# A change to a kernel

A Trainium2 kernel in Tile. Each change is traced through the code before it is run; then its result is given, and at the end why.

## The inputs

From the reference program:

~~~python
D_MODEL = 1024
BATCH = 1
SEQ = 1024
DEPTH = 2
N_MIXERS = 2
N_A_LAYERS = (DEPTH + 1) // 2
N_B_LAYERS = DEPTH // 2
RMS_EPS = 1e-6
LRU_WIDTH = D_MODEL
LRU_HEADS = 4
LRU_BLOCK = LRU_WIDTH // LRU_HEADS
CONV_WIDTH = 4
LRU_C = 8.0
RWKV_HEAD = 64
RWKV_HEADS = D_MODEL // RWKV_HEAD
DECAY_LORA = 64
AAA_LORA = 64
GATE_LORA = 128
RWKV_GN_EPS = 64e-5
MEM_LEN = 256
MEM_HEADS = 4
MEM_HEAD_DIM = D_MODEL // MEM_HEADS
D_FF = 4 * D_MODEL
kernel_name = "hybrid_rglru_rwkv7_memxattn"
~~~

The reference program's inputs, by name, type and shape:

~~~text
x: float32 [1, 1024, 1024]
mem: float32 [1, 256, 1024]
ln_gains: float32 [2, 6, 1024]
mem_norm: float32 [1024]
a_conv_w: float32 [1, 4, 1024]
a_conv_b: float32 [1, 1024]
a_w_in: float32 [1, 1024, 2048]
a_b_in: float32 [1, 2048]
a_gate_w: float32 [1, 2, 4, 256, 256]
a_gate_b: float32 [1, 2, 4, 256]
a_lambda: float32 [1, 1024]
a_w_out: float32 [1, 1024, 1024]
a_b_out: float32 [1, 1024]
b_mu: float32 [1, 6, 1024]
b_w_rkv: float32 [1, 3, 1024, 1024]
b_w0: float32 [1, 1024]
b_w1: float32 [1, 1024, 64]
b_w2: float32 [1, 64, 1024]
b_a0: float32 [1, 1024]
b_a1: float32 [1, 1024, 64]
b_a2: float32 [1, 64, 1024]
b_g1: float32 [1, 1024, 128]
b_g2: float32 [1, 128, 1024]
b_k_k: float32 [1, 1024]
b_k_a: float32 [1, 1024]
b_r_k: float32 [1, 16, 64]
b_gn_g: float32 [1, 1024]
b_gn_b: float32 [1, 1024]
b_w_o: float32 [1, 1024, 1024]
c_w_q: float32 [2, 1024, 1024]
c_w_kv: float32 [2, 1024, 2048]
c_w_o: float32 [2, 1024, 1024]
m_w_up: float32 [2, 1024, 4096]
m_w_down: float32 [2, 4096, 1024]
~~~

## The kernel

This version passes the check below. Parts that the changes do not touch are left out, as marked.

~~~python
from contextlib import ExitStack
import concourse.bass as bass
import concourse.tile as tile
from concourse import mybir
from concourse.masks import make_identity
F32 = mybir.dt.float32
F32R = mybir.dt.float32r
AF = mybir.ActivationFunctionType
ALU = mybir.AluOpType
AX = mybir.AxisListType
PSUM = bass.MemoryType.PSUM
DRAM = bass.MemoryType.DRAM
BUFS = {"u": 38, "wr": 4}
D = 1024
KT = 8
# ... lines 16 to 25 left out
class Net:
    def __init__(self, ctx, tc, I, plan=None):
        self.rec = plan is None
        self.plan = [] if self.rec else plan
        self.taken = self.loaded = self.split_done = 0
        self.raws, self.parts = {}, {}
        self.depth = 2
        self.I = I
# ... lines 34 to 40 left out
        self.up = ctx.enter_context(tc.tile_pool(name="up", bufs=1))
        self.zp = ctx.enter_context(tc.tile_pool(name="zp", bufs=1))
        self.sp = ctx.enter_context(tc.tile_pool(name="sp", bufs=24))
# ... lines 44 to 47 left out
        self.ident = self.const([128, 128], "ident")
        if not self.rec:
            make_identity(nc, self.ident)
        self.nhalf = self.const([128, 16], "nhalf")
        nc.gpsimd.memset(self.nhalf, -0.5)
        self.cols()
    def nm(self, s):
        self.n += 1
        return f"{s}{self.n}"
    def const(self, shape, name):
# ... lines 58 to 65 stand in the diff
        return self.sp.tile([128, 4], F32, name=self.nm("s"), tag="s")[:, :n]
    def psum_layout(self, two, one):
        if self.rec:
            self.pp = self.pq = Nothing()
            return
        if self.pstack is not None:
            self.pstack.close()
        self.pstack = self.ctx.enter_context(ExitStack())
        pool = lambda n, b: self.pstack.enter_context(self.tc.tile_pool(name=self.nm(n), bufs=b, space=PSUM))
        self.pp = pool("pp", two)
        self.pq = pool("pq", one) if one else None
    def psum(self):
        return self.pp.tile([128, 1024], F32, name=self.nm("p"), tag="p")
    def bank(self):
        return self.pq.tile([128, 512], F32, name=self.nm("q"), tag="q")
    def dram(self, shape):
        n = self.nm("d")
        return self.dp.tile(shape, F32, name=n, tag=n)
    def cols(self):
        nc, I = self.nc, self.I
        rows = []
        def add(name, ap, n):
            rows.append((name, ap.rearrange("a (k p) -> (a k) p", p=128), n * 8))
        add("ln", I["ln_gains"].rearrange("l g d -> (l g) d"), 12)
        add("mem_norm", I["mem_norm"].rearrange("(a d) -> a d", a=1), 1)
        add("conv_w", I["a_conv_w"][0], 4)
        add("conv_b", I["a_conv_b"], 1)
        add("b_in", I["a_b_in"].rearrange("a (b d) -> (a b) d", d=1024), 2)
        add("gate_b", I["a_gate_b"].rearrange("a g h d -> (a g) (h d)"), 2)
        add("lam", I["a_lambda"], 1)
        add("mu", I["b_mu"][0], 6)
        add("w0", I["b_w0"], 1)
        add("a0", I["b_a0"], 1)
# ... lines 99 to 104 stand in the diff
        pos = 0
        batch = []
        start = 0
        def flush():
            nonlocal batch, start
            t = self.unit()
# ... lines 111 to 114 left out
            p = self.psum()
            nc.tensor.transpose(p[:, :o], t[:o, 0:128], self.ident[:o, :o])
            nc.vector.tensor_copy(self.colt[:, start:start + o], p[:, :o])
            start += o
            batch = []
        for name, ap, n in rows:
            if sum(b[1] for b in batch) + n > 128:
                flush()
            batch.append((ap, n))
            self.coli[name] = pos
            pos += n
        flush()
    def col(self, name, k):
        i = self.coli[name] + k
        return self.colt[:, i:i + 1]
    def colv(self, name, n=8):
        i = self.coli[name]
        return self.colt[:, i:i + n]
    def bcast(self, row):
        t = self.unit()
        self.nc.sync.dma_start(t, row.partition_broadcast(128))
        return t
    def split(self, src, h=None, l=None, view=None):
        h = self.unit(F32R) if h is None else h
        l = self.unit(F32R) if l is None else l
        hv, lv = (h, l) if view is None else (view(h), view(l))
        self.nc.scalar.copy(hv, src)
        self.nc.vector.tensor_sub(lv, src, hv)
        return h, l
    def load(self, desc):
        kind, w = desc[0], desc[1]
        raw = self.unit(tag="wr")
        dma = self.nc.sync.dma_start
        if kind == "f":
            dma(raw.rearrange("p (k f) -> p k f", f=128), w.rearrange("(k p) f -> p k f", p=128))
        elif kind == "k":
            n = 128 // len(w)
            for i, r in enumerate(w):
                dma(raw[i * n:i * n + n], r)
        elif kind == "g":
            for g in range(2):
                dma(raw[:, g * 512:g * 512 + 512].rearrange("p (k j) -> p k j", k=2),
                    w[g].rearrange("(k p) j -> p k j", p=128))
        elif kind == "h":
            dma(raw.rearrange("p (k f) -> p k f", f=512), w.rearrange("(k p) f -> p k f", p=128))
        return raw
    def take(self, desc):
        if self.rec:
            self.plan.append(desc)
            return Nothing(), Nothing()
        i = self.taken
        assert self.plan[i][0] == desc[0], (self.plan[i], desc)
        self.taken += 1
        n = len(self.plan)
        while self.loaded < min(n, i + 1 + self.depth + BUFS["wr"] - 1):
            self.raws[self.loaded] = self.load(self.plan[self.loaded])
            self.loaded += 1
            self.advance(i)
        self.advance(i)
        return self.parts.pop(i)
# ... lines 175 to 183 left out
    def mm3(self, o, a, b, first, last):
        ah, al = a
        bh, bl = b
        mm = self.nc.tensor.matmul
        mm(o, ah, bh, start=first, stop=False)
        mm(o, ah, bl, start=False, stop=False)
        mm(o, al, bh, start=False, stop=last)
    def rstd(self, src, junk, n=D, eps=EPS):
        nc = self.nc
        ss = self.small(1)
        nc.scalar.activation(junk, src, AF.Square, accum_out=ss)
# ... lines 195 to 204 left out
    def half(self, n=512):
# ... lines 206 to 208 left out
        at = lambda t, k: t[k // m][:, (k % m) * n:(k % m) * n + n]
        return [(at(h, k), at(l, k)) for k in range(KT)]
    def transpose_in(self, xs, g, raw=None):
        nc = self.nc
        n = 128 * len(xs)
        dst = self.half(n)
# ... lines 215 to 227 left out
    def fphase(self, w, fs, x, evac):
        for i in range(0, len(fs), 2):
            pair = fs[i:i + 2]
            ws = [self.wf(w, f) for f in pair]
            ps = [self.psum() for _ in pair]
            for hf in range(2):
                for (wh, wl), p in zip(ws, ps):
                    for k in range(KT):
                        ks = slice(k * 128, k * 128 + 128)
                        s = slice(hf * 512, hf * 512 + 512)
                        self.mm3(p[:, s], (wh[:, ks], wl[:, ks]), x[hf][k],
                                 k == 0, k == KT - 1)
            for f, p in zip(pair, ps):
                evac(f, p)
    def tphase(self, rows, z, post):
# ... lines 243 to 247 left out
        ws = [self.wk(r) for r in rows]
        zsplit(1)
        for tt in range(8):
# ... lines 251 to 253 left out
            for k in range(KT):
                ks = slice(k * 128, k * 128 + 128)
                wh, wl = ws[k]
# ... lines 257 to 260 left out
    def tail(self, grow, xsrc, xdst, nextg, raw=None, last=False):
        nc = self.nc
        gb = self.bcast(grow)
        st = {"xs": []}
        xt = []
        rawt = None if raw is None else self.halves(raw)
        def post(tt, src):
# ... lines 268 to 281 left out
    def head(self, x, g, raw=None):
        xt = []
        rawt = None if raw is None else self.halves(raw)
        for hf in range(2):
# ... lines 286 to 300 left out
        nc.scalar.activation(a, a, AF.Exp, scale=-1.0)
# ... lines 302 to 307 left out
    def rglru(self, xt, post):
        nc, I = self.nc, self.I
# ... lines 310 to 326 left out
        def g_head(hd):
            wh, wl = self.take(("g", I["a_gate_w"][0, :, hd]))
            for j in range(2):
                k = 2 * hd + j
                t = []
                for g in range(2):
                    p = self.psum()
                    for hf in range(2):
                        s = slice(hf * 512, hf * 512 + 512)
                        for i in range(2):
                            o = (g * 2 + i) * 256 + j * 128
                            _, ch, cl = conv[2 * hd + i]
# ... lines 339 to 380 left out
    def memkv(self, layer):
        nc, I = self.nc, self.I
# ... lines 383 to 390 left out
        for q in range(2):
            p = self.psum()
            for f in range(4):
                wh, wl = self.wf(w, q * 4 + f)
# ... lines 395 to 398 left out
        ps = [self.psum() for _ in range(2)]
        for k in range(KT):
            wh, wl = self.wk(w[k * 128:k * 128 + 128, 1024:2048])
# ... lines 402 to 406 left out
        vt = [self.split(p) for p in ps]
        return kt, vt
    def xattn(self, layer, xt, post):
        nc, I = self.nc, self.I
# ... lines 411 to 414 left out
        kt, vt = self.memkv(layer)
        z = self.big()
        def scores(hd, hf):
            p = self.psum()
            for i in range(4):
                tt = hf * 4 + i
                ts = slice(tt * 128, tt * 128 + 128)
# ... lines 422 to 432 left out
            for i in range(4):
                s = slice(i * 256, i * 256 + 256)
                nc.scalar.activation(e[:, s], p[:, s], AF.Exp, bias=mx[:, i:i + 1], scale=1.0 / 16.0, accum_out=sm[:, i:i + 1])
            nc.vector.reciprocal(sm, sm)
            for i in range(4):
                s = slice(i * 256, i * 256 + 256)
                nc.vector.tensor_scalar(e[:, s], e[:, s], sm[:, i:i + 1], None, ALU.mult)
            return e
        def flip(e):
            p = self.psum()
            for mt in range(2):
                for i in range(4):
                    nc.tensor.transpose(p[:, mt * 512 + i * 128:mt * 512 + i * 128 + 128],
                                        e[:, i * 256 + mt * 128:i * 256 + mt * 128 + 128], self.ident)
            return self.split(p)
        def values(hd, hf, pt):
            ph, pl = pt
            p = self.psum()
            for j in range(2):
                c = slice(hd * 256 + j * 128, hd * 256 + j * 128 + 128)
                for mt in range(2):
                    s = slice(mt * 512, mt * 512 + 512)
                    vh, vl = vt[mt]
                    self.mm3(p[:, j * 512:j * 512 + 512], (vh[:, c], vl[:, c]), (ph[:, s], pl[:, s]), mt == 0, mt == 1)
            nc.scalar.copy(z[:, 2 * hd:2 * hd + 2, hf * 512:hf * 512 + 512], p.rearrange("p (j t) -> p j t", t=512))
        steps = [(hd, hf) for hd in range(4) for hf in range(2)]
        es, pts = {}, {}
        for i in range(len(steps) + 2):
            if i < len(steps):
                es[i] = scores(*steps[i])
            if 1 <= i <= len(steps):
                pts[i - 1] = flip(es.pop(i - 1))
            if i >= 2:
# ... lines 466 to 472 stand in the diff
        def do_up(c):
            out = []
            def evac(f, p):
                r = self.unit()
                nc.scalar.activation(r, p, AF.Relu)
                nc.scalar.activation(r, r, AF.Square)
                out.append(self.split(r))
            self.fphase(up, [2 * c, 2 * c + 1], xt, evac)
            return out
        def do_down(c, r2):
            ws = [self.wk(down[(2 * c + j) * 128:(2 * c + j) * 128 + 128, :]) for j in range(2)]
            for tt in range(8):
                ts = slice(tt * 128, tt * 128 + 128)
                p = self.psum()
                for j in range(2):
                    rh, rl = r2[j]
                    wh, wl = ws[j]
                    for n in range(2):
                        s = slice(n * 512, n * 512 + 512)
                        self.mm3(p[:, s], (rh[:, ts], rl[:, ts]), (wh[:, s], wl[:, s]), j == 0, j == 1)
                if c == 0:
                    nc.scalar.copy(acc[:, tt, :], p)
                else:
                    nc.vector.tensor_add(acc[:, tt, :], acc[:, tt, :], p)
                if c == NC - 1:
                    post(tt, acc[:, tt, :])
# ... lines 499 to 504 stand in the diff
def rwkv_consts(self):
    nc = self.nc
    c = self.const
    self.omu = c([128, 48], "omu")
    nc.vector.tensor_scalar(self.omu, self.colv("mu", 48), -1.0, 1.0, ALU.mult, ALU.add)
    self.w0h = c([128, 8], "w0h")
    nc.vector.tensor_scalar(self.w0h, self.colv("w0"), 0.5, None, ALU.mult)
    self.a0h = c([128, 8], "a0h")
    nc.vector.tensor_scalar(self.a0h, self.colv("a0"), 0.5, None, ALU.mult)
    self.kah = c([128, 8], "kah")
    nc.vector.tensor_scalar(self.kah, self.colv("k_a"), 0.5, None, ALU.mult)
    self.kam = c([128, 8], "kam")
    nc.vector.tensor_scalar(self.kam, self.colv("k_a"), -1.0, 1.0, ALU.mult, ALU.add)
    self.ind = c([128, 2], "ind")
    nc.gpsimd.memset(self.ind, 0.0)
    nc.gpsimd.memset(self.ind[0:64, 0:1], 1.0)
    nc.gpsimd.memset(self.ind[64:128, 1:2], 1.0)
    self.id64 = c([128, 64], "id64")
    nc.vector.tensor_add(self.id64, self.ident[:, 0:64], self.ident[:, 64:128])
    self.mask1 = c([128, 128], "mask1")
    nc.gpsimd.memset(self.mask1, 1.0)
    self.mask2 = c([128, 64], "mask2")
    nc.gpsimd.memset(self.mask2, 1.0)
    for h in range(2):
        r = slice(h * 64, h * 64 + 64)
        nc.gpsimd.affine_select(self.mask1[r, 0:64], self.mask1[r, 0:64], pattern=[[1, 64]], base=0,
                                channel_multiplier=-1, compare_op=ALU.is_ge, fill=0.0)
        nc.gpsimd.affine_select(self.mask2[r, :], self.mask2[r, :], pattern=[[1, 64]], base=-1,
# ... lines 533 to 539 stand in the diff
    l = [self.unit(F32R) for _ in range(KT)]
    for k in range(KT):
        m = self.unit()
        mv = m.rearrange("p (h t) -> p h t", h=2)
        nc.scalar.activation(mv, X[:, :, k, :], AF.Copy, scale=self.omu[:, i * 8 + k:i * 8 + k + 1])
        mu = self.col("mu", i * 8 + k)
        nc.vector.scalar_tensor_tensor(mv[:, :, 1:], X[:, :, k, :511], mu, mv[:, :, 1:], ALU.mult, ALU.add)
# ... lines 547 to 621 stand in the diff
    wa2 = self.split(raw)
    d01 = self.unit()
    nc.gpsimd.memset(d01, 1.0)
    nc.gpsimd.memset(d01[:, ::64], 0.0)
    xr = rwkv_make_mix(self, X, 0)
    Ps = {}
    def decay(f):
        cs = slice(f * 128, f * 128 + 128)
        c1 = lambda t: t[:, f:f + 1]
        pw, pa = self.psum(), self.psum()
        for p, r in ((pw, slice(0, 64)), (pa, slice(64, 128))):
            for hf in range(2):
                s = slice(hf * 512, hf * 512 + 512)
                self.mm3(p[:, s], (wa2[0][r, cs], wa2[1][r, cs]), (hwa[0][r, s], hwa[1][r, s]), True, True)
        lw = self.unit()
        nc.scalar.activation(lw, pw, AF.Tanh, bias=c1(self.w0h), scale=0.5)
        a = self.unit()
        nc.scalar.activation(a, pa, AF.Tanh, bias=c1(self.a0h), scale=0.5)
        nc.vector.tensor_scalar(lw, lw, -LC, -LC, ALU.mult, ALU.add)
        nc.vector.tensor_scalar(a, a, 0.5, 0.5, ALU.mult, ALU.add)
        nc.sync.dma_start(Ad[cs, :], a)
        cu = self.unit()
        nc.vector.tensor_tensor_scan(cu, d01, lw, 0.0, ALU.mult, ALU.add)
        P = lw
        nc.scalar.activation(P, cu, AF.Exp)
        nc.scalar.activation(cu, cu, AF.Exp, scale=-1.0)
        nc.sync.dma_start(Pd[cs, :], P)
        nc.sync.dma_start(IPd[cs, :], cu)
        nc.gpsimd.tensor_copy(self.pc.rearrange("p (c q) -> p c q", q=8)[:, :, f], P[:, 63::64])
        Ps[f] = P
    def evac_r(f, p):
        t = self.unit()
        nc.scalar.copy(t, p)
        nc.sync.dma_start(rT[f * 128:f * 128 + 128, :], t)
        r = self.unit()
        nc.vector.tensor_mul(r, Ps.pop(f), p)
        nc.sync.dma_start(MVd[:, :, f, 64:128].rearrange("c p t -> p c t"), r.rearrange("p (c t) -> p c t", t=64))
    for f in range(8):
        decay(f)
        self.fphase(I["b_w_rkv"][0, 0], [f], xr, evac_r)
    self.psum_layout(2, 4)
    xk = rwkv_make_mix(self, X, 2)
    mts = {}
    st_k = {}
    ch = lambda t: t.rearrange("p (c t) -> p c t", t=64)
    def prep(f, pk):
        cs = slice(f * 128, f * 128 + 128)
        c1 = lambda t: t[:, f:f + 1]
        P, IP, a, r = (self.unit() for _ in range(4))
        for t, d in ((a, Ad), (r, rT), (P, Pd), (IP, IPd)):
            nc.sync.dma_start(t, d[cs, :])
        kk = self.unit()
        nc.scalar.activation(kk, pk, AF.Copy, scale=self.col("k_k", f))
        kp = self.unit()
        nc.vector.tensor_scalar(kp, a, self.col("k_a", f), c1(self.kam), ALU.mult, ALU.add)
        nc.vector.tensor_mul(kp, kp, pk)
        sq = self.unit()
        nc.scalar.activation(sq, kk, AF.Square)
        nc.vector.scalar_tensor_tensor(r, r, self.col("r_k", f), kp, ALU.mult, ALU.mult)
        at = self.unit()
        nc.vector.scalar_tensor_tensor(ch(at)[:, :, 1:], ch(kk)[:, :, 1:], -1.0, ch(P)[:, :, :63], ALU.mult, ALU.mult)
        nc.vector.tensor_scalar(at[:, ::64], kk[:, ::64], -1.0, None, ALU.mult)
        nc.sync.dma_start(MVd[:, :, f, 0:64].rearrange("c p t -> p c t"), ch(at))
        nc.vector.tensor_mul(a, a, kk)
        nc.vector.tensor_mul(a, a, IP)
        nc.vector.tensor_mul(kp, kp, IP)
        for h in range(2):
            rs = slice(h * 64, h * 64 + 64)
# ... lines 690 to 708 stand in the diff
                                  d2[par * 64:par * 64 + 64, h * 8:h * 8 + 8])
        mt = self.unit()
        dv = self.db[:, f * 16:f * 16 + 16].rearrange("p (a t) -> p t a", a=2)
        for e in range(2):
            pg = self.bank()
            for c in range(8):
                s = slice(c * 64, c * 64 + 64)
                sc = slice(e * 512 + c * 64, e * 512 + c * 64 + 64)
                for h in range(2):
                    rs = slice(h * 64, h * 64 + 64)
                    mm(pg[rs, s], a[rs, sc], at[rs, sc], start=True, stop=True)
            nc.vector.tensor_tensor(mt[:, e * 512:e * 512 + 512].rearrange("p (t a i) -> p t a i", a=2, i=64),
                                    pg.rearrange("p (t a i) -> p t a i", a=2, i=64),
                                    dv[:, e * 4:e * 4 + 4].unsqueeze(3).broadcast_to([128, 4, 2, 64]), ALU.mult)
# ... lines 723 to 727 left out
    def solve(q):
# ... lines 729 to 736 left out
        for s in range(31):
            n, m = s + 1, 31 - s
            tv = tmp[:, :n * m].rearrange("p (j t) -> p j t", t=m)
            nc.vector.tensor_tensor(tv, xv_[:, 0:n, s:s + 1].broadcast_to([128, n, m]),
                                    Lv[:, s:s + 1, s + 1:].broadcast_to([128, n, m]), ALU.mult)
            nc.vector.tensor_tensor(xv_[:, 0:n, s + 1:], xv_[:, 0:n, s + 1:], tv, ALU.add)
# ... lines 743 to 745 left out
    def merge(q):
        for f in (2 * q, 2 * q + 1):
# ... lines 748 to 757 left out
            mc = ch(mts.pop(f))
            r0 = [slice(h * 64, h * 64 + 32) for h in range(2)]
            r1 = [slice(h * 64 + 32, h * 64 + 64) for h in range(2)]
            ps = self.bank()
            for c in range(16):
                s = slice(c * 32, c * 32 + 32)
                for h in range(2):
                    mm(ps[r1[h], s], mc[r0[h], c, 32:64], XN[r0[h], s], start=True, stop=True, tile_position=(h * 64, h * 64 + 32))
            for h in range(2):
                nc.scalar.copy(XN[r1[h], 512:1024], ps[r1[h], :])
            ps = self.bank()
            for c in range(16):
                s = slice(c * 32, c * 32 + 32)
                for h in range(2):
                    mm(ps[r0[h], s], XN[r1[h], 512 + c * 32:544 + c * 32], xc[r1[h], c, 32:64],
                       start=True, stop=True, tile_position=(h * 64 + 32, h * 64))
            for h in range(2):
                nc.scalar.copy(xc[r0[h], :, 32:64], ps[r0[h], :].rearrange("p (c t) -> p c t", t=32))
            nc.sync.dma_start(XTd[:, :, f, :].rearrange("c p t -> p c t"), xc)
    def after(f):
        if 0 <= f < 8:
            gram(f)
            if f % 2 == 1:
                solve(f // 2)
        if f >= 3 and f % 2 == 1 and f // 2 - 1 < 4:
            merge(f // 2 - 1)
    for f in range(8):
        self.fphase(I["b_w_rkv"][0, 1], [f], xk, prep)
# ... lines 786 to 876 stand in the diff
        sm = lambda: self.sp.tile([128, 8], F32, name=self.nm("g8"), tag="g8", bufs=8)
        mean, var, rs_ = sm(), sm(), sm()
        nc.vector.tensor_reduce(mean, yv, op=ALU.add, axis=AX.X)
        nc.gpsimd.tensor_scalar(mean, mean, 1.0 / 64, 0.0, ALU.mult, ALU.add)
        nc.vector.tensor_tensor(yv, yv, b8(mean), ALU.subtract)
        nc.scalar.activation(y2, yv, AF.Square)
        nc.vector.tensor_reduce(var, y2, op=ALU.add, axis=AX.X)
# ... lines 884 to 899 stand in the diff
    pend = None
    for c in range(16):
        load(c + 2)
        s = cst[c]
        sv, gts, mvs, pcc, xu = s["sv"], s["gts"], s["mvs"], s["pcc"], s["xu"]
        xtc = xu[:, 0:512].rearrange("p (q t) -> p q t", t=64)
        pcs = xu[:, 512:1024].rearrange("p (q t) -> p q t", t=64)
        dbv = self.db[:, 0:128].rearrange("p (q a t) -> p q a t", a=2, t=8)[:, :, c % 2, c // 2:c // 2 + 1]
        gt_of = lambda q: gts[q // 2][:, q % 2]
        W, U, S, wsb = [], [], [], []
        y = self.unit()
        yp = self.bank()
        Y = yp.rearrange("p (q i) -> p q i", i=64)
        for m in range(2):
            ph = self.bank()
            reg = [ph[:, x * 256:x * 256 + 256].rearrange("p (q i) -> p q i", i=64) for x in range(2)]
            W.append(reg[0]); U.append(reg[1]); S.append(reg[0])
            for q, h in heads:
                mm(W[m][hr[h], q, :], gt_of(m * 4 + q)[:, h, 0:64], svv(sv)[:, m * 4 + q, h, :], start=True, stop=True)
            w_ = y[:, 512 + m * 256:768 + m * 256].rearrange("p (q i) -> p q i", i=64)
# ... lines 920 to 931 stand in the diff
            for q, h in heads:
                mm(U[m][hr[h], q, :], xtc[hr[h], m * 4 + q, :], wsb[m][hr[h], q, :], start=True, stop=True)
            for h in range(2):
                nc.vector.tensor_tensor(svv(sv)[hr[h], qs, h, :], U[m][hr[h]], dbv[hr[h], qs].broadcast_to([64, 4, 64]), ALU.mult)
        scan_gram(c + 1, (2,))
        if c < 15:
            for m in range(2):
                qs = slice(m * 4, m * 4 + 4)
                for q, h in heads:
                    mm(S[m][hr[h], q, :], gt_of(m * 4 + q)[:, h, 128:192], svv(sv)[:, m * 4 + q, h, :], start=True, stop=True)
                for h in range(2):
                    nc.vector.tensor_add(svv(cst[c + 1]["sv"])[hr[h], qs, h, :], pcs[hr[h], qs, :], S[m][hr[h]])
        scan_gram(c + 1, (3,))
        for m in range(2):
            for q, h in heads:
                mm(Y[hr[h], m * 4 + q, :], gt_of(m * 4 + q)[:, h, 64:128], svv(sv)[:, m * 4 + q, h, :], start=False,
                   stop=(m == 1 and q == 3))
        nc.scalar.copy(y[:, 0:512], yp)
        s["y"] = y
        if pend is not None:
            flip_out(*pend)
        pend = c, post_chunk(c)
    flip_out(*pend)
    self.psum_layout(4, 0)
    w = I["b_w_o"][0]
    rows = []
    for q in range(4):
        for h in range(2):
            rows.append([w[(2 * q + pp) * 128 + h * 64:(2 * q + pp) * 128 + h * 64 + 64, :] for pp in range(2)])
# ... lines 961 to 966 stand in the diff
    net.rglru(xt, post)
    for l in range(2):
# ... lines 969 to 975 stand in the diff
        if l == 0:
# ... lines 977 to 983 stand in the diff
    from concourse.bass_utils import run_bass_kernel_spmd
    nc = bacc.Bacc("TRN2", target_bir_lowering=False, num_devices=1)
    arrays, I = {}, {}
    for name in inputs:
        a = np.ascontiguousarray(inputs[name])
        arrays["in_" + name] = a
        I[name] = nc.dram_tensor("in_" + name, a.shape, mybir.dt.from_np(a.dtype), kind="ExternalInput").ap()
# ... lines 991 to 998 left out
~~~

## The check

Each version is built for the chip and then run in the instruction-level simulator with its race detector on. The run must end, and the outputs must be finite and agree with the reference within bounds. A version can fail by a data race, a semaphore race, a deadlock, NaN or inf, wrong values, a read of memory that it has not written, or a refusal by the build. The simulator fills memory that was never written with NaN and refuses most reads of bytes that still belong to an earlier tile. Tile gives a tile its slot at its first write; tiles of one tag take their slots in the order in which the code first writes them, while other ready work may be reordered; a deadlock over slots is found when the kernel is built.

## Change 1, to the kernel above

~~~diff
--- before.py
+++ after.py
@@ -58,8 +58,8 @@
         return self.cpool.tile(shape, F32, name=name, tag=name)
     def unit(self, dt=F32, tag="u"):
         return self.up.tile([128, 1024], dt, name=self.nm(tag), tag=tag, bufs=BUFS[tag])
-    def big(self):
-        return self.zp.tile([128, 8, 1024], F32, name=self.nm("z"), tag="z")
+    def big(self, dt=F32):
+        return self.zp.tile([128, 8, 1024], dt, name=self.nm("z"), tag="z")
     def halves(self, t):
         return t.rearrange("p (h k) t -> p h (k t)", h=2).rearrange("p h (k t) -> p h k t", t=512)
     def small(self, n=4):
@@ -99,6 +99,8 @@
         add("k_k", I["b_k_k"], 1)
         add("k_a", I["b_k_a"], 1)
         add("r_k", I["b_r_k"].rearrange("a h d -> a (h d)"), 1)
+        add("gn_g", I["b_gn_g"], 1)
+        add("gn_b", I["b_gn_b"], 1)
         total = sum(r[2] for r in rows)
         self.colt = self.const([128, total], "colt")
         self.coli = {}
@@ -466,7 +468,7 @@
                 values(*steps[i - 2], pts.pop(i - 2))
         w = I["c_w_o"][layer]
         self.tphase([w[k * 128:k * 128 + 128, :] for k in range(KT)], z, post)
-    def mlp(self, layer, xt, acc, post):
+    def mlp(self, layer, xt, acc, post, late=None):
         nc, I = self.nc, self.I
         up, down = I["m_w_up"][layer], I["m_w_down"][layer]
         NC = 16
@@ -499,6 +501,8 @@
         prev = do_up(0)
         for c in range(NC):
             nxt = do_up(c + 1) if c + 1 < NC else None
+            if late is not None and c == NC - 2:
+                late()
             do_down(c, prev)
             prev = nxt
 LC = 0.5 * 0.6065306597126334
@@ -533,7 +537,10 @@
                                 channel_multiplier=-1, compare_op=ALU.is_ge, fill=0.0)
     self.db = c([128, 256], "db")
     self.pc = c([128, 128], "pc")
-    self.bon = c([128, 128], "bon")
+    self.ones = c([128, 128], "ones")
+    nc.gpsimd.memset(self.ones, 0.0)
+    for h in range(2):
+        nc.gpsimd.memset(self.ones[h * 64:h * 64 + 64, h * 64:h * 64 + 64], 1.0)
 def rwkv_make_mix(self, X, i):
     nc = self.nc
     h = [self.unit(F32R) for _ in range(KT)]
@@ -547,75 +554,62 @@
         nc.vector.scalar_tensor_tensor(m[:, 512:513], X[:, 0, k, 511:512], mu, m[:, 512:513], ALU.mult, ALU.add)
         self.split(m, h[k], l[k])
     return [[(h[k][:, s], l[k][:, s]) for k in range(KT)] for s in (slice(0, 512), slice(512, 1024))]
-def rwkv(self, X, xt, post):
+def rwkv_lora_weights(self, parts):
+    nc = self.nc
+    raw = self.unit()
+    rv = raw.rearrange("p (k c) -> p k c", c=128)
+    now, prev = self.unit(), self.unit()
+    o = 0
+    for w, mu, n in parts:
+        cs = slice(o, o + n)
+        nc.sync.dma_start(rv[:, :, cs], w.rearrange("(k p) c -> p k c", p=128))
+        i = self.coli["mu"] + mu * 8
+        for dst, m in ((now, self.omu[:, mu * 8:mu * 8 + 8]), (prev, self.colt[:, i:i + 8])):
+            nc.vector.tensor_tensor(dst.rearrange("p (k c) -> p k c", c=128)[:, :, cs], rv[:, :, cs],
+                                    m.unsqueeze(2).broadcast_to([128, 8, n]), ALU.mult)
+        o += n
+    return [self.split(t) for t in (prev, now)]
+def rwkv_early(self):
+    rwkv_consts(self)
+    I = self.I
+    return rwkv_lora_weights(self, [(I["b_w1"][0], 1, 64), (I["b_a1"][0], 4, 64)])
+def rwkv(self, X, xt, lw_wa, post):
     nc, I = self.nc, self.I
     mm = nc.tensor.matmul
-    rwkv_consts(self)
+    hgd = self.dram([128, 1024])
     Vd = self.dram([1024, 2, 8, 64])
     MVd = self.dram([16, 128, 8, 128])
     STd = self.dram([16, 128, 8, 128])
     XTd = self.dram([16, 128, 8, 64])
-    G1d = self.dram([1024, 2, 8, 64])
-    G2d = self.dram([1024, 2, 8, 64])
-    Gd, rT, Ad, Pd, IPd = (self.dram([1024, 1024]) for _ in range(5))
+    G1d, G2d = (self.dram([128, 8, 1024]) for _ in range(2))
+    rT, Ad, Pd, IPd, PRd = (self.dram([1024, 1024]) for _ in range(5))
     Ld = self.dram([8, 2, 2, 16, 32, 32])
     Xd = self.dram([8, 2, 2, 16, 32, 32])
     Xnd = self.dram([8, 2, 2, 16, 32, 32])
-    def lora_in(parts, finish):
-        raw = self.unit()
-        rv = raw.rearrange("p (k c) -> p k c", c=128)
-        o = 0
-        for w, mu, n in parts:
-            nc.sync.dma_start(rv[:, :, o:o + n], w.rearrange("(k p) c -> p k c", p=128))
-            o += n
-        now, prev = self.unit(), self.unit()
-        nv, pv = (t.rearrange("p (k c) -> p k c", c=128) for t in (now, prev))
-        o = 0
-        for w, mu, n in parts:
-            for k in range(KT):
-                nc.scalar.activation(nv[:, k, o:o + n], rv[:, k, o:o + n], AF.Copy, scale=self.omu[:, mu * 8 + k:mu * 8 + k + 1])
-                nc.scalar.activation(pv[:, k, o:o + n], rv[:, k, o:o + n], AF.Copy, scale=self.col("mu", mu * 8 + k))
-            o += n
-        sp = [self.split(t) for t in (prev, now)]
-        ps = []
-        for wh, wl in sp:
-            p = self.psum()
-            for hf in range(2):
-                s = slice(hf * 512, hf * 512 + 512)
+    def lora_in(lw, finish):
+        ps = [self.psum() for _ in range(2)]
+        for hf in range(2):
+            s = slice(hf * 512, hf * 512 + 512)
+            for (wh, wl), p in zip(lw, ps):
                 for k in range(KT):
                     ks = slice(k * 128, k * 128 + 128)
                     self.mm3(p[:, s], (wh[:, ks], wl[:, ks]), xt[hf][k], k == 0, k == KT - 1)
-            ps.append(p)
         sh = self.unit()
         nc.scalar.copy(sh, ps[0])
         hid = self.unit()
         nc.vector.tensor_copy(hid[:, 0:1], ps[1][:, 0:1])
         nc.vector.tensor_add(hid[:, 1:], ps[1][:, 1:], sh[:, :1023])
         finish(hid)
-        return self.split(hid)
+        return hid
     def fin_wa(h):
         nc.scalar.activation(h[0:64, :], h[0:64, :], AF.Tanh)
     def fin_g(h):
         nc.scalar.activation(h, h, AF.Tanh, scale=0.5)
         nc.vector.tensor_scalar(h, h, 0.5, 0.5, ALU.mult, ALU.add)
-    hwa = lora_in([(I["b_w1"][0], 1, 64), (I["b_a1"][0], 4, 64)], fin_wa)
-    hg = lora_in([(I["b_g1"][0], 5, 128)], fin_g)
-    raw = self.unit()
-    nc.sync.dma_start(raw, I["b_g2"][0])
-    g2 = self.split(raw)
-    gg = self.bcast(I["b_gn_g"][0])
-    for tt in range(8):
-        ts = slice(tt * 128, tt * 128 + 128)
-        p = self.psum()
-        for n in range(2):
-            s = slice(n * 512, n * 512 + 512)
-            self.mm3(p[:, s], (hg[0][:, ts], hg[1][:, ts]), (g2[0][:, s], g2[1][:, s]), True, True)
-        g = self.unit()
-        nc.scalar.copy(g, p)
-        nc.sync.dma_start(Gd[ts, :], g)
-        nc.gpsimd.tensor_mul(g, g, gg)
-        for h in range(2):
-            nc.sync.dma_start(G1d[ts, h], g.rearrange("p (q h i) -> p h q i", q=8, h=2)[:, h])
+    hwa = self.split(lora_in(lw_wa, fin_wa))
+    lw_g = rwkv_lora_weights(self, [(I["b_g1"][0], 5, 128)])
+    hg = lora_in(lw_g, fin_g)
+    nc.sync.dma_start(hgd, hg)
     raw = self.unit()
     nc.sync.dma_start(raw[0:64, :], I["b_w2"][0])
     nc.sync.dma_start(raw[64:128, :], I["b_a2"][0])
@@ -690,19 +684,17 @@
             ob, ok = (0, 64) if h == 0 else (64, 0)
             nc.sync.dma_start(STd[:, rs, f, ob:ob + 64].rearrange("c p t -> p c t"), ch(a)[rs])
             nc.sync.dma_start(STd[:, rs, f, ok:ok + 64].rearrange("c p t -> p c t"), ch(kp)[rs])
-        st_k[f] = sq, r, a, at
+        nc.sync.dma_start(PRd[cs, :], r)
+        st_k[f] = sq, a, at
     def gram(f):
-        sq, pr, a, at = st_k.pop(f)
+        sq, a, at = st_k.pop(f)
         ps = self.bank()
         for tt in range(8):
             ts = slice(tt * 128, tt * 128 + 128)
             mm(ps[:, tt * 2:tt * 2 + 2], sq[:, ts], self.ind, start=True, stop=True)
-            mm(ps[:, 16 + tt * 2:18 + tt * 2], pr[:, ts], self.ind, start=True, stop=True)
         d2 = self.sp.tile([128, 16], F32, name=self.nm("d2"), tag="d2", bufs=3)
         nc.vector.tensor_scalar(d2.rearrange("p (h t) -> p h t", h=2), ps[:, 0:16].rearrange("p (t h) -> p h t", h=2), 1e-24, None, ALU.max)
         nc.vector.reciprocal(d2, d2)
-        nc.vector.tensor_copy(self.bon.rearrange("p (t q h) -> p t q h", t=8, h=2)[:, :, f, :],
-                              ps[:, 16:32].rearrange("p (t h) -> p t h", h=2))
         for par in range(2):
             for h in range(2):
                 nc.sync.dma_start(self.db[h * 64:h * 64 + 64, f * 16 + par * 8:f * 16 + par * 8 + 8],
@@ -786,91 +778,107 @@
         after(f - 1)
     xv = rwkv_make_mix(self, X, 3)
     after(7)
-    gb = self.bcast(I["b_gn_b"][0])
-    for n in range(2):
-        ns = slice(n * 512, n * 512 + 512)
-        ws = []
-        for kk in range(4):
-            wh, wl = self.take(("h", I["b_w_rkv"][0, 2][kk * 256:kk * 256 + 256, ns]))
-            ws += [(wh[:, s], wl[:, s]) for s in (slice(0, 512), slice(512, 1024))]
-        for q in range(4):
-            p = self.psum()
-            for a in range(2):
-                tt = 2 * q + a
-                ts = slice((tt % 4) * 128, (tt % 4) * 128 + 128)
-                for k in range(KT):
-                    xh, xl = xv[tt // 4][k]
-                    self.mm3(p[:, a * 512:a * 512 + 512], (xh[:, ts], xl[:, ts]), ws[k], k == 0, k == KT - 1)
-            t = self.unit()
-            nc.scalar.copy(t, p)
-            g = self.unit()
-            nc.sync.dma_start(g.rearrange("p (a c) -> p a c", a=2),
-                              Gd[q * 256:q * 256 + 256, ns].rearrange("(a p) c -> p a c", p=128))
-            u = self.unit()
-            bv = self.bon.rearrange("p (t g) -> p t g", t=8)[:, 2 * q:2 * q + 2, n * 8:n * 8 + 8]
-            h4 = lambda x: x.rearrange("p (a g i) -> p a g i", a=2, i=64)
-            nc.vector.tensor_tensor(h4(u), h4(t), bv.unsqueeze(3).broadcast_to([128, 2, 8, 64]), ALU.mult)
-            nc.gpsimd.tensor_tensor(u.rearrange("p (a c) -> p a c", a=2), u.rearrange("p (a c) -> p a c", a=2),
-                                    gb[:, ns].unsqueeze(1).broadcast_to([128, 2, 512]), ALU.add)
-            nc.vector.tensor_mul(u, u, g)
-            for src, dst in ((t, Vd), (u, G2d)):
-                sv = src.rearrange("p (a q h i) -> p a h q i", a=2, q=4, h=2)
-                for a in range(2):
-                    tt = 2 * q + a
-                    for h in range(2):
-                        nc.sync.dma_start(dst[tt * 128:tt * 128 + 128, h, n * 4:n * 4 + 4, :], sv[:, a, h])
-    after(9)
+    lowr = self.big(F32R)
+    raw = self.unit()
+    nc.sync.dma_start(raw, hgd)
+    hg = self.split(raw, lowr[:, 0, :], lowr[:, 1, :])
+    raw = self.unit()
+    nc.sync.dma_start(raw, I["b_g2"][0])
+    g2 = self.split(raw, lowr[:, 2, :], lowr[:, 3, :])
+    def evac_v(f, p):
+        cs = slice(f * 128, f * 128 + 128)
+        vt = self.unit()
+        nc.scalar.copy(vt, p)
+        pr = self.unit()
+        nc.sync.dma_start(pr, PRd[cs, :])
+        vk = self.unit()
+        for e in range(2):
+            pt = self.bank()
+            for i in range(4):
+                tt = e * 4 + i
+                nc.tensor.transpose(pt[:, i * 128:i * 128 + 128], vt[:, tt * 128:tt * 128 + 128], self.ident)
+            nc.scalar.copy(vk[:, e * 512:e * 512 + 512], pt)
+        for h in range(2):
+            nc.sync.dma_start(Vd[:, h, f, :].rearrange("(t p) i -> p t i", p=128),
+                              vk.rearrange("p (t h i) -> p h t i", h=2, i=64)[:, h])
+        g1 = self.unit()
+        for e in range(2):
+            s = slice(e * 512, e * 512 + 512)
+            bp = self.bank()
+            mm(bp, self.ones, pr[:, s], start=True, stop=True)
+            nc.vector.tensor_mul(vt[:, s], vt[:, s], bp)
+            gp = self.bank()
+            self.mm3(gp, (g2[0][:, cs], g2[1][:, cs]), (hg[0][:, s], hg[1][:, s]), True, True)
+            nc.scalar.activation(g1[:, s], gp, AF.Copy, scale=self.col("gn_g", f))
+            nc.vector.scalar_tensor_tensor(vt[:, s], vt[:, s], self.col("gn_b", f), gp, ALU.add, ALU.mult)
+        for src, dst in ((g1, G1d), (vt, G2d)):
+            for h in range(2):
+                nc.sync.dma_start(dst[(f % 2) * 64:(f % 2) * 64 + 64, (f // 2) * 2 + h, :], src[h * 64:h * 64 + 64, :])
+    for f in range(8):
+        self.fphase(I["b_w_rkv"][0, 2], [f], xv, evac_v)
+        if f == 0:
+            after(9)
     z = self.big()
-    zv = z.rearrange("p (q h) t -> p q h t", h=2)
     svv = lambda t: t.rearrange("p (q h i) -> p q h i", q=8, h=2)
     hr = [slice(0, 64), slice(64, 128)]
     heads = [(q, h) for q in range(4) for h in range(2)]
-    cst = {}
+    cst, gs = {}, [None]
+    mvb = [[self.unit()[:, 0:768].rearrange("p (q h w) -> p q h w", q=2, h=2) for _ in range(4)] for _ in range(2)]
+    for b in mvb:
+        for mv in b:
+            for h in range(2):
+                nc.gpsimd.memset(mv[hr[1 - h], :, h, :], 0.0)
     def load(c):
         if c >= 16:
             return
         ct = slice(c * 64, c * 64 + 64)
-        st, sv, xu, gu = (self.unit() for _ in range(4))
+        st, sv, xu = (self.unit() for _ in range(3))
         nc.sync.dma_start(st, STd[c].rearrange("p q t -> p (q t)"))
         pcc = self.pc[:, c * 8:c * 8 + 8].unsqueeze(2)
-        mvs = []
-        for m in range(2):
-            mv = self.unit()[:, 0:768].rearrange("p (q w) -> p q w", w=192)
-            nc.sync.dma_start(mv[:, :, 0:128], MVd[c, :, m * 4:m * 4 + 4, :])
-            nc.gpsimd.tensor_tensor(mv[:, :, 128:192], self.id64.unsqueeze(1).broadcast_to([128, 4, 64]),
-                                    pcc[:, m * 4:m * 4 + 4].broadcast_to([128, 4, 64]), ALU.mult)
-            mvs.append(mv)
+        mvs = mvb[c % 2]
         for h in range(2):
             nc.sync.dma_start(svv(sv)[hr[1 - h], :, h, :], Vd[ct, h])
         nc.sync.dma_start(xu[:, 0:512].rearrange("p (q t) -> p q t", t=64), XTd[c])
-        for h in range(2):
-            nc.sync.dma_start(gu[hr[h], 0:512].rearrange("p (q i) -> p q i", i=64), G1d[ct, h])
-            nc.sync.dma_start(gu[hr[h], 512:1024].rearrange("p (q i) -> p q i", i=64), G2d[ct, h])
-        cst[c] = dict(st=st, sv=sv, xu=xu, gu=gu, mvs=mvs, pcc=pcc, gts=[])
-    def scan_gram(c, gs):
+        if c % 2 == 0:
+            gs[0] = [self.unit().rearrange("p (k t) -> p k t", t=128) for _ in range(2)]
+            for t, d in zip(gs[0], (G1d, G2d)):
+                nc.sync.dma_start(t, d[:, :, c * 64:c * 64 + 128])
+        cst[c] = dict(st=st, sv=sv, xu=xu, gs=gs[0], mvs=mvs, pcc=pcc, gts=[])
+    def load_mv(c):
+        if c >= 16:
+            return
+        mvs, pcc = cst[c]["mvs"], cst[c]["pcc"]
+        for g, mv in enumerate(mvs):
+            for h in range(2):
+                qs = slice(2 * g, 2 * g + 2)
+                nc.sync.dma_start(mv[hr[h], :, h, 0:128], MVd[c, hr[h], qs, :])
+                if c < 15:
+                    nc.gpsimd.tensor_tensor(mv[hr[h], :, h, 128:192], self.id64[hr[h]].unsqueeze(1).broadcast_to([64, 2, 64]),
+                                            pcc[hr[h], qs].broadcast_to([64, 2, 64]), ALU.mult)
+    def scan_gram(c, groups):
         if c >= 16:
             return
         s = cst[c]
-        for g in gs:
+        for g in groups:
             gt = self.unit()[:, 0:768].rearrange("p (q h w) -> p q h w", q=2, h=2)
             pg = self.psum()
             pv = pg.rearrange("p (h x) -> p h x", h=2)[:, :, 0:384].rearrange("p h (q w) -> p q h w", q=2)
-            mv = s["mvs"][g // 2]
+            mv = s["mvs"][g]
             for pp in range(2):
                 pr = 2 * g + pp
                 for h in range(2):
-                    mm(pv[:, pp, h, :], s["st"][hr[h], pr * 128:pr * 128 + 128], mv[hr[h], pr % 4, :], start=True, stop=True)
+                    mm(pv[:, pp, h, :], s["st"][:, pr * 128:pr * 128 + 128], mv[:, pp, h, :], start=True, stop=True)
             for h in range(2):
                 o = hr[1 - h]
                 nc.vector.tensor_tensor(gt[o, :, h, 0:64], pv[o, :, h, 0:64],
                                         self.mask2[o].unsqueeze(1).broadcast_to([64, 2, 64]), ALU.mult)
-                nc.scalar.copy(gt[hr[h], :, h, 0:64], mv[hr[h], (2 * g) % 4:(2 * g) % 4 + 2, 0:64])
+                nc.scalar.copy(gt[hr[h], :, h, 0:64], mv[hr[h], :, h, 0:64])
             nc.vector.tensor_tensor(gt[:, :, :, 64:192], pv[:, :, :, 64:192],
                                     self.mask1.unsqueeze(1).unsqueeze(1).broadcast_to([128, 2, 2, 128]), ALU.mult)
             s["gts"].append(gt)
     def post_chunk(c):
         s = cst.pop(c)
-        y, gu = s["y"], s["gu"]
+        y = s["y"]
         yv = y[:, 0:512].rearrange("p (q i) -> p q i", i=64)
         y2 = y[:, 512:1024].rearrange("p (q i) -> p q i", i=64)
         b8 = lambda t: t.unsqueeze(2).broadcast_to([128, 8, 64])
@@ -884,16 +892,19 @@
         nc.gpsimd.tensor_scalar(var, var, 1.0 / 64, 64e-5, ALU.mult, ALU.add)
         nc.gpsimd.tensor_tensor(rs_, var, self.nhalf[:, :8], ALU.pow)
         nc.vector.tensor_tensor(yv, yv, b8(rs_), ALU.mult)
-        nc.vector.tensor_mul(y[:, 0:512], y[:, 0:512], gu[:, 0:512])
-        nc.vector.tensor_add(y[:, 0:512], y[:, 0:512], gu[:, 512:1024])
-        return y
-    def flip_out(c, y):
+        return y, s["gs"]
+    def flip_out(c, yg):
+        y, (g1, g2) = yg
         p = self.bank()
         for q in range(4):
             nc.tensor.transpose(p[:, q * 128:q * 128 + 128], y[:, q * 128:q * 128 + 128], self.ident)
-        nc.scalar.copy(zv[:, :, :, c * 64:c * 64 + 64], p.rearrange("p (q h t) -> p q h t", q=4, h=2))
-    load(0)
-    load(1)
+        o = z[:, :, c * 64:c * 64 + 64]
+        t = slice((c % 2) * 64, (c % 2) * 64 + 64)
+        nc.vector.tensor_mul(o, p.rearrange("p (k t) -> p k t", t=64), g1[:, :, t])
+        nc.gpsimd.tensor_add(o, o, g2[:, :, t])
+    for c in range(2):
+        load(c)
+        load_mv(c)
     for h in range(2):
         nc.gpsimd.memset(svv(cst[0]["sv"])[hr[h], :, h, :], 0.0)
     scan_gram(0, range(4))
@@ -920,12 +931,13 @@
             nc.scalar.copy(w_, W[m])
             wsb.append(w_)
             for q, h in heads:
-                mm(Y[hr[h], m * 4 + q, :], mvs[m][hr[h], q, 64:128], svv(sv)[hr[h], m * 4 + q, h, :],
+                mm(Y[hr[h], m * 4 + q, :], mvs[(m * 4 + q) // 2][:, q % 2, h, 64:128], svv(sv)[:, m * 4 + q, h, :],
                    start=(m == 0 and q == 0), stop=False)
             if c < 15:
                 for h in range(2):
                     nc.gpsimd.tensor_tensor(pcs[hr[h], m * 4:m * 4 + 4, :], svv(sv)[hr[h], m * 4:m * 4 + 4, h, :],
                                             pcc[hr[h], m * 4:m * 4 + 4].broadcast_to([64, 4, 64]), ALU.mult)
+        load_mv(c + 2)
         scan_gram(c + 1, (0, 1))
         for m in range(2):
             qs = slice(m * 4, m * 4 + 4)
@@ -961,6 +973,7 @@
     self.tphase(rows, z, post)
 def network(net, I, out):
     x = [I["x"][0]] + [net.dram([1024, 1024]) for _ in range(5)] + [out[0]]
+    early = []
     g = lambda l, i: I["ln_gains"][l, i]
     xt = net.head(x[0], net.lncol(0, 0))
     post, nxt = net.tail(g(0, 1), x[0], x[1], net.lncol(0, 2))
@@ -969,7 +982,7 @@
         if l == 1:
             raw, xt = nxt
             post, nxt = net.tail(g(1, 1), x[3], x[4], net.lncol(1, 2))
-            rwkv(net, raw, xt, post)
+            rwkv(net, raw, xt, early[0], post)
         post, xt = net.tail(g(l, 3), x[3 * l + 1], x[3 * l + 2], net.lncol(l, 4))
         net.xattn(l, nxt, post)
         acc = net.big()
@@ -977,7 +990,7 @@
             post, nxt = net.tail(g(0, 5), x[2], x[3], net.lncol(1, 0), raw=acc)
         else:
             post, nxt = net.tail(g(1, 5), x[5], x[6], None, last=True)
-        net.mlp(l, xt, acc, post)
+        net.mlp(l, xt, acc, post, (lambda: early.append(rwkv_early(net))) if l == 0 else None)
 def kernel(**inputs):
     import numpy as np
     import concourse.bacc as bacc
~~~

### Trace

1. Hunks in order.
- `big(dt)`: a dtype for tag `z` (one slot, 32 KiB).
- `cols`: rows `gn_g`, `gn_b`, 8 columns each in `colt`.
- `mlp(..., late)`: callback after the last `do_up`, before `do_down(14)`.
- `rwkv_consts`: `bon` replaced by `ones`.
- `rwkv_lora_weights`, `rwkv_early`: LoRA weights scaled by Vector broadcasts, four `u` tiles kept from layer 0.
- `rwkv` head: `hgd`, `PRd`, G1d/G2d as [128,8,1024]; the g product leaves the start.
- `prep`/`gram`: the r·k product goes to `PRd`.
- V phase: `lowr` in `z`, `fphase` with `evac_v`, `after(9)` at f=0.
- Scan: eight persistent `mvb` tiles, `gs` pairs, `load_mv`, K=128 matmuls, `flip_out` applying g.
- `network`: `early` passed through.

2. `cols`. The batches are 96+8=104; 32+8+16+16+8+48=128; then 40+16=56. Each is at most 128, so `flush` still fits a 128-row tile, and `total` is 288. The old use `self.bcast(I["b_gn_g"][0])` of 1024 values fits a [1,1024] input. `col("gn_g", f)` reads columns written in the third flush.

3. SBUF space. `u` 38×4096=155648, `wr` 16384, `z` 32768: 204800. Printed constants after the change, padded to 32: ident 512, nhalf 64, colt 1152, omu 192, four of 32 = 128, ind 32, id64 256, mask1 512, mask2 256, db 1024, pc 512, ones 512 = 5152. `sp`: 24×32+3×64+8×32=1216. The sum is 211168 against about 212992 usable (the Trainium skill's SBUF page: 224 KiB less 16 KiB of scratch). Growth is 64 bytes and 1824 remain; constants in left-out lines are unseen.

4. `late`. Does the early work find its operands? `rwkv_early` calls `rwkv_consts`, which writes `omu` before `rwkv_lora_weights` reads it; `coli["mu"]` is set in `cols`. `late` fires at c=14, once, before `early[0]` is read at l=1. In the recording pass the same calls run on `Nothing`, so both passes see the same takes; `late` takes none.

5. Slots at that point. After `do_up(15)`, `xt` (16) is dead. Live: tail row 1, r2 of chunks 14 and 15 8, prepared weights about 4, then 7 from the callback: 20. Four remain through `do_down(15)` while `post` builds the next 16. In that chunk r2 (4), its weights (4) and `lw_wa` (4) make 12, less than the 16 that `ws` alone holds in `tphase` for eight rows under the same kind of `post`. The body of `post` is left out, but this comparison leaves room.

6. LoRA values. `lw` is [prev, now], so `ps[0]` is the shifted part; `hid[:,1:] = ps[1][:,1:] + sh[:,:1023]` is the old formula. Peak: xt 16, tail row 1, weights 4, hwa 2, raw/now/prev 3, splits 4 = 30. This closes under 38.

7. `lowr`. Its slot was held by `acc`, which is X. The last X read is `rwkv_make_mix(self, X, 3)`, printed before `lowr`'s first write, so the slot is released. Only planes 0–3 are written and only those are read, through `hg` and `g2`. `z = self.big()` first receives data in `flip_out`, after the last `evac_v`. The F32R planes are produced by `scalar.copy` and `tensor_sub` into F32R views, so the matmul operands have a matching producer.

8. V orientation. `fphase` gives p as [channel of f, token]. Each transpose puts tokens on partitions: `vk[p, tt*128+h*64+i]`, stored as `Vd[t*128+p, h, f, i]`. The old store had channel order (q h i) with f=n*4+q, the same place. Overwriting `vt` after the transposes is WAR, which Tile orders.

9. Bonus and gate. `ones` is block diagonal, so `bp` is the per-head sum of r·r_k·kp at every channel of that head. `PRd` is written from r after the product with `kp`, and that product is traced before `kp` takes `IP`. Result: g1=g·gn_g and vt=(v·bonus+gn_b)·g, equal to the old u. Vector reads one PSUM input per instruction here, within the skill's PSUM page limit. `gp` is read by Scalar and Vector; would that collide? The same page calls read against read a collision, but Tile serializes same-bank pairs from two engines.

10. Banks in this phase: `pp` 2×2 plus `pq` 4 = 8. `pt`, `bp`, `gp` are each consumed within the loop trip, so no bank waits on itself. Each `mm` output is 512 fp32, one bank. `after(9)` runs only `merge(3)`; tiles for f=6,7 exist because `after(7)` has run `gram(7)` and `solve(3)`. Slots: xv 16, row 1, weights 6, mts 2, evac 4 = 29 before merge's temporaries; `merge(2)` already runs beside xv with two more mts.

11. G layout. Row (f%2)*64+i, plane (f//2)*2+h. The transpose of `y[:, q*128...]` gives partition (f%2)*64+i and column q*128+h*64+t, so plane q*2+h. For c=5, `gs` was loaded at c=4 from columns 256:384 and the slice is 64:128, tokens 320:384. This agrees with `rows` in the output projection.

12. `mvb` contents. Off-diagonal blocks are zeroed over all 192 columns; diagonal 0:128 comes from DMA, 128:192 from `pcc`. At c=15 the last part is not rewritten, but c=13 wrote it in `mvb[1]`; the resulting gt columns are finite and the S step is skipped. So no unwritten byte enters a matmul.

13. K=128 matmuls. The gram reads all of `st`, loaded in full; zeros in `mv[hr[1-h],:,h]` remove the other head. In Y, `sv[hr[1-h],:,h]` is V, finite, times zero. Indices: f=m*4+q, tile f//2, plane q%2, for m=1,q=3 tile 3 plane 1. The `start` flags still clear each 64-partition half once, at q=0.

14. Reuse of `mvb`. Can `load_mv(c+2)` overwrite a needed operand? Chunk c's mv is read in `scan_gram(c, ...)` during trip c-1 and in the first Y matmuls of trip c, both printed before `load_mv(c+2)`. Trip 13 loads 15; trips 14 and 15 return.

15. Slots in the scan, even c. Entry: mvb 8, row 1, sv/xu/gts of c 6, st/sv/xu of c+1 3, y of c-1 1, gs of two pairs 4 = 23. `load(c+2)` adds 5: 28. y adds 1; three gts add 3: 32. The S step then ends `xu[c]`, so the fourth gt stays at 32. Prepared weights with `self.depth = 2` are two entries, 4 tiles: 36 of 38. A greater depth set in a left-out line would raise this, but none is printed. Odd trips add no pair, and the older pair goes at the flip.

16. Forecast. No printed line gives a race, unwritten read or wrong index. The riskiest change is the `u` slot demand of the scan, closing at 36 of 38 with `self.depth = 2`; the riskiest access is the `mvb` rewrite, closed by `load_mv(c + 2)` following the Y matmuls. The forecast is a pass, with a slot deadlock as the leading alternative.

Verdict before the run: it passes the check (chance of passing: 78 in 100).

### Result

The version passed the check.

## Why change 1 passed

A near version deadlocked:

~~~text
DeadlockException: Deadlock detected!
Tile u1686_12195 (needed by I-12198, InstTensorTensor from kernel.py::804) is waiting for a slot of tag 'u' of pool 'up' (bufs=38); all of that tag's slots are held by u1294_8991, u1580_11218, u1581_11219, u1608_11597, u1609_11598, u1621_11702, u1624_11743, u1625_11744, u1626_11745, u1627_11746, u1628_11747, u1629_11748, u1630_11749, u1631_11750, u1632_11751, u1633_11752, u1634_11753, u1635_11754, u1636_11755, u1637_11756, u1638_11757, u1639_11758, u1650_11832, u1665_12106, u1666_12107, u1668_12112, u1669_12113, u1670_12116, u1671_12118, u1673_12122, u1674_12123, u1676_12128, u1677_12129, u167 [cut]
[cut]
~~~

From that version to this one (the hunks that bear on the fault; 8 others are left out):

~~~diff
--- before.py
+++ after.py
@@ -59,6 +59,6 @@
     def unit(self, dt=F32, tag="u"):
         return self.up.tile([128, 1024], dt, name=self.nm(tag), tag=tag, bufs=BUFS[tag])
-    def big(self):
-        return self.zp.tile([128, 8, 1024], F32, name=self.nm("z"), tag="z")
+    def big(self, dt=F32):
+        return self.zp.tile([128, 8, 1024], dt, name=self.nm("z"), tag="z")
     def halves(self, t):
         return t.rearrange("p (h k) t -> p h (k t)", h=2).rearrange("p h (k t) -> p h k t", t=512)
@@ -100,4 +100,6 @@
         add("k_a", I["b_k_a"], 1)
         add("r_k", I["b_r_k"].rearrange("a h d -> a (h d)"), 1)
+        add("gn_g", I["b_gn_g"], 1)
+        add("gn_b", I["b_gn_b"], 1)
         total = sum(r[2] for r in rows)
         self.colt = self.const([128, total], "colt")
@@ -777,52 +779,49 @@
     xv = rwkv_make_mix(self, X, 3)
     after(7)
+    lowr = self.big(F32R)
     raw = self.unit()
     nc.sync.dma_start(raw, hgd)
-    hg = self.split(raw)
+    hg = self.split(raw, lowr[:, 0, :], lowr[:, 1, :])
     raw = self.unit()
     nc.sync.dma_start(raw, I["b_g2"][0])
-    g2 = self.split(raw)
-    gg, gb = self.bcast(I["b_gn_g"][0]), self.bcast(I["b_gn_b"][0])
-    for n in range(2):
-        ns = slice(n * 512, n * 512 + 512)
-        ws = []
-        for kk in range(4):
-            wh, wl = self.take(("h", I["b_w_rkv"][0, 2][kk * 256:kk * 256 + 256, ns]))
-            ws += [(wh[:, s], wl[:, s]) for s in (slice(0, 512), slice(512, 1024))]
-        for q in range(4):
-            p = self.psum()
-            for a in range(2):
-                tt = 2 * q + a
-                ts = slice((tt % 4) * 128, (tt % 4) * 128 + 128)
-                for k in range(KT):
-                    xh, xl = xv[tt // 4][k]
-                    self.mm3(p[:, a * 512:a * 512 + 512], (xh[:, ts], xl[:, ts]), ws[k], k == 0, k == KT - 1)
-            t, u, g1 = self.unit(), self.unit(), self.unit()
-            nc.scalar.copy(t, p)
-            bv = self.bon.rearrange("p (t g) -> p t g", t=8)[:, 2 * q:2 * q + 2, n * 8:n * 8 + 8]
-            h4 = lambda x: x.rearrange("p (a g i) -> p a g i", a=2, i=64)
-            nc.vector.tensor_tensor(h4(u), h4(t), bv.unsqueeze(3).broadcast_to([128, 2, 8, 64]), ALU.mult)
-            nc.gpsimd.tensor_tensor(u.rearrange("p (a c) -> p a c", a=2), u.rearrange("p (a c) -> p a c", a=2),
-                                    gb[:, ns].unsqueeze(1).broadcast_to([128, 2, 512]), ALU.add)
-            for a in range(2):
-                ts = slice((2 * q + a) * 128, (2 * q + a) * 128 + 128)
-                s = slice(a * 512, a * 512 + 512)
-                gp = self.bank()
-                self.mm3(gp, (hg[0][:, ts], hg[1][:, ts]), (g2[0][:, ns], g2[1][:, ns]), True, True)
-                nc.vector.tensor_mul(u[:, s], u[:, s], gp)
-                nc.vector.tensor_mul(g1[:, s], gg[:, ns], gp)
-            for src, dst in ((t, Vd), (u, G2d), (g1, G1d)):
-                sv = src.rearrange("p (a q h i) -> p a h q i", a=2, q=4, h=2)
-                for a in range(2):
-                    tt = 2 * q + a
-                    for h in range(2):
-                        nc.sync.dma_start(dst[tt * 128:tt * 128 + 128, h, n * 4:n * 4 + 4, :], sv[:, a, h])
-    after(9)
+    g2 = self.split(raw, lowr[:, 2, :], lowr[:, 3, :])
+    def evac_v(f, p):
+        cs = slice(f * 128, f * 128 + 128)
+        vt = self.unit()
+        nc.scalar.copy(vt, p)
+        pr = self.unit()
+        nc.sync.dma_start(pr, PRd[cs, :])
+        vk = self.unit()
+        for e in range(2):
+            pt = self.bank()
+            for i in range(4):
+                tt = e * 4 + i
+                nc.tensor.transpose(pt[:, i * 128:i * 128 + 128], vt[:, tt * 128:tt * 128 + 128], self.ident)
+            nc.scalar.copy(vk[:, e * 512:e * 512 + 512], pt)
+        for h in range(2):
+            nc.sync.dma_start(Vd[:, h, f, :].rearrange("(t p) i -> p t i", p=128),
+                              vk.rearrange("p (t h i) -> p h t i", h=2, i=64)[:, h])
+        g1 = self.unit()
+        for e in range(2):
+            s = slice(e * 512, e * 512 + 512)
+            bp = self.bank()
+            mm(bp, self.ones, pr[:, s], start=True, stop=True)
+            nc.vector.tensor_mul(vt[:, s], vt[:, s], bp)
+            gp = self.bank()
+            self.mm3(gp, (g2[0][:, cs], g2[1][:, cs]), (hg[0][:, s], hg[1][:, s]), True, True)
+            nc.scalar.activation(g1[:, s], gp, AF.Copy, scale=self.col("gn_g", f))
+            nc.vector.scalar_tensor_tensor(vt[:, s], vt[:, s], self.col("gn_b", f), gp, ALU.add, ALU.mult)
+        for src, dst in ((g1, G1d), (vt, G2d)):
+            for h in range(2):
+                nc.sync.dma_start(dst[(f % 2) * 64:(f % 2) * 64 + 64, (f // 2) * 2 + h, :], src[h * 64:h * 64 + 64, :])
+    for f in range(8):
+        self.fphase(I["b_w_rkv"][0, 2], [f], xv, evac_v)
+        if f == 0:
+            after(9)
     z = self.big()
-    zv = z.rearrange("p (q h) t -> p q h t", h=2)
     svv = lambda t: t.rearrange("p (q h i) -> p q h i", q=8, h=2)
     hr = [slice(0, 64), slice(64, 128)]
     heads = [(q, h) for q in range(4) for h in range(2)]
-    cst = {}
+    cst, gs = {}, [None]
     mvb = [[self.unit()[:, 0:768].rearrange("p (q h w) -> p q h w", q=2, h=2) for _ in range(4)] for _ in range(2)]
     for b in mvb:
~~~

The near version ran out of slots in the V phase, where tag `u` has 38. It deadlocked at the first tile of its variable `u` there, in the `h4(u)` multiply. By the code it held `xv` 16, tail row 1, `hg` and `g2` 4, `gg` and `gb` 2, `ws` 8, two prepared weight entries 4 (`self.depth = 2`; `advance` is left out) and the two `mts` that only `after(9)` releases: 37. `t` made 38, so `u1686_12195` was a 39th. The printed holder list shows the run of sixteen, `u1624_11743` to `u1639_11758`; its end is cut, so `t` as last holder is likely. Every holder had a use later in the code, and `after(9)` came after both passes of the `n` loop.

The passing version puts `hg` and `g2` in `lowr`, the `z` slot that X has left, reads the norm gain and bias from `colt` columns, keeps one weight pair per `fphase` call, and calls `after(9)` at `f == 0`. Its count is 16 + 1 + 2 + 4 + 2 + 4 = 29 before merge's temporaries.

The kernel before the change held about 35 there: `gb` only, and no `hg`, `g2` or `gg`.

The rule, from the section on the check and the message: tiles of one tag are first written in code order, and a tile waits when all slots are held.

The trace in hindsight. The forecast was right. Step 10 decided it: it counted 29 of 38 in the V phase, where the near version needed a 39th slot; step 7 supports it by showing that `lowr` takes the `z` slot after X's last read. Step 16 ranked the scan as the tightest place at 36, and that sum recounts correctly. Step 5 rested on the left-out body of `post`; steps 5, 6, 10 and 15 took two prepared entries from `self.depth = 2` with `advance` left out; step 3 could not see every constant. The pass settles the space doubt and the slot doubts of steps 5, 10 and 15 for the build. A chip was not run.

To carry over. When a phase of a kernel gains long-lived tiles of a shared tag, count every holder at each new tile, including prefetched weights and results whose last reader is called only after the loop. Moving operands to an idle slot of another tag, keeping fewer weight pairs at once, or calling that reader earlier can free slots.
